# A change to a kernel

A Trainium2 kernel in raw Bass. Each change is traced through the code before it is run; then its result is given, and at the end why.

## The inputs

From the reference program:

~~~python
D_MODEL = 1024
BATCH = 1
SEQ = 2048
DEPTH = 1
DEC_BATCH = 8
DEC_SEQ = 4
PAST_LEN = 16384
PAGE_SIZE = 128
N_META = 16
D_MIX = D_MODEL
D_POOL = D_MIX // 2
D_REC = D_MIX - D_POOL
POOL_WINDOWS = (2, 4, 8, 16)
N_POOL_GROUPS = len(POOL_WINDOWS)
POOL_GROUP = D_POOL // N_POOL_GROUPS
POOL_BUF = max(POOL_WINDOWS) - 1
REC_HEAD_F = 128
N_REC_HEADS = D_REC // REC_HEAD_F
REC_HEAD_I = D_REC // N_REC_HEADS
REC_CHUNK = 64
D_FF = 2816
CONV_W = 3
D_IN = D_POOL + 4 * D_REC
EPS = 1e-6
kernel_name = 'hymba_pool_hgrn2_convffn_step'
_drawn_inputs = setup_inputs
def setup_inputs(seed: int = 0) -> dict:
    key = jax.random.key(seed)
    ks = jax.random.split(key, 21)
    nrm = lambda k, shape, s: jax.random.normal(k, shape, jnp.float32) * s
    return {
        'x_prompt': nrm(ks[0], (BATCH, SEQ, D_MODEL), 1.0),
        'x_sample': nrm(ks[1], (DEC_BATCH, DEC_SEQ, D_MODEL), 1.0),
        'state_pool': nrm(ks[2], (DEPTH, DEC_BATCH, POOL_BUF, D_POOL), 1.0),
        'state_rec': nrm(ks[3], (DEPTH, DEC_BATCH, N_REC_HEADS, REC_HEAD_F, REC_HEAD_I), 0.3),
        'state_conv': nrm(ks[4], (DEPTH, DEC_BATCH, CONV_W - 1, D_FF), 1.0),
        'meta_tokens': nrm(ks[5], (N_META, D_MODEL), 1.0),
        'norm1_g': 1.0 + nrm(ks[6], (DEPTH, D_MODEL), 0.02),
        'w_in': nrm(ks[7], (DEPTH, D_MODEL, D_IN), D_MODEL ** -0.5),
        'w_pool': nrm(ks[8], (DEPTH, N_POOL_GROUPS, POOL_GROUP, POOL_GROUP), POOL_GROUP ** -0.5),
        'pool_scale': 1.0 + nrm(ks[9], (DEPTH, D_POOL), 0.02),
        'lb_raw': nrm(ks[10], (DEPTH, D_REC), 0.1),
        'rec_norm_g': 1.0 + nrm(ks[11], (DEPTH, REC_HEAD_I), 0.02),
        'w_out': nrm(ks[12], (DEPTH, D_MIX, D_MODEL), D_MIX ** -0.5),
        'norm2_g': 1.0 + nrm(ks[13], (DEPTH, D_MODEL), 0.02),
        'w_a': nrm(ks[14], (DEPTH, D_MODEL, D_FF), D_MODEL ** -0.5),
        'w_b': nrm(ks[15], (DEPTH, D_MODEL, D_FF), D_MODEL ** -0.5),
        'conv_w': nrm(ks[16], (DEPTH, CONV_W, D_FF), CONV_W ** -0.5),
        'conv_b': nrm(ks[17], (DEPTH, D_FF), 0.01),
        'w_down': nrm(ks[18], (DEPTH, D_FF, D_MODEL), D_FF ** -0.5),
        'final_g': 1.0 + nrm(ks[19], (D_MODEL,), 0.02),
    }
def setup_inputs(seed=0):
    import zlib
    import numpy as np
    out = dict(_drawn_inputs(seed))
    spreads = {}
    factors = {'meta_tokens': 4.452,
     'pool_scale': 5.268,
     'rec_norm_g': 6.982,
     'norm2_g': 2.751,
     'conv_b': 8.0,
     'final_g': 2.843}
    for name, (base, spread) in spreads.items():
        noise = np.random.default_rng([zlib.crc32(name.encode()), seed]).standard_normal(out[name].shape)
        drawn = base * np.exp(spread * noise) if base else spread * noise
        out[name] = __import__('jax').numpy.asarray(drawn.astype(out[name].dtype))
    for name, factor in factors.items():
        out[name] = (out[name] * factor).astype(out[name].dtype)
    return out
~~~

## The kernel

This version passes the check below. Parts that the changes do not touch are left out, as marked.

~~~python
from contextlib import ExitStack, contextmanager
import numpy as np
import concourse.bass as bass
from concourse import mybir
F32 = mybir.dt.float32
F32R = mybir.dt.float32r
ALU = mybir.AluOpType
ACT = mybir.ActivationFunctionType
P = 128
D_MODEL = 1024
SEQ = 2048
DEC_BATCH = 8
# ... lines 13 to 22 left out
HEAD = N_META + SAMPLES
SEQS = 1 + DEC_BATCH
BLOCK = 512
BLOCKS = SEQ // BLOCK
TILES = BLOCK // P
WIDE = HEAD + BLOCK
CUT = HEAD + BLOCK // 2
FRONT, BACK = slice(0, CUT), slice(CUT, WIDE)
# ... lines 31 to 33 left out
UNITS = 96
U_F, U_Q, U_V, U_U, U_GATE, U_OUT, U_UP, U_DOWN = 0, 4, 8, 12, 16, 20, 28, 72
# ... lines 36 to 41 left out
FIRST_HALF_BANKS = (5, 6, 7, 4, 0)
# ... lines 43 to 54 left out
C_HMASK = C_RESET + WIDE
# ... lines 56 to 59 left out
def shape_tables():
# ... lines 61 to 68 left out
    reset = np.ones(WIDE, np.float32)
# ... lines 70 to 72 left out
    t[:, C_RESET:C_RESET + WIDE] = reset
# ... lines 74 to 85 left out
class Order:
    def __init__(self, engine, sem):
        self.engine, self.sem, self.base, self.n = engine, sem, 0, 0
    def mark(self, instruction):
        instruction.then_inc(self.sem, 1)
        self.n += 1
# ... lines 92 to 101 left out
def trunk_step(nc, x_prompt, x_sample, state_pool, state_rec, state_conv, meta_tokens, vectors, w_in, w_pool,
               w_out, w_a, w_b, w_down, final_g, tables,
               y_prompt, y_sample, pool_prompt, rec_prompt, conv_prompt, pool_sample, rec_sample, conv_sample):
    with ExitStack() as ctx:
        def sb(name, shape, dt=F32):
            return ctx.enter_context(nc.sbuf_tensor(name, shape, dt))
        def sem(name):
            return ctx.enter_context(nc.semaphore(name))
        h_hi = sb("h_hi", [P, KD, WIDE], F32R)
        h_lo = sb("h_lo", [P, KD, WIDE], F32R)
        x_tok = sb("x_tok", [P, TILES + 1, D_MODEL])
        with nc.sbuf_tensor("w_raw", [P, 4, 2, UNIT], F32) as w_raw:
            pass
        w_both = sb("w_both", [P, 4, 2, UNIT], F32R)
        w_lo = w_both[:, :, 0, :]
        w_hi = w_both[:, :, 1, :]
        w_split = nc.dram_tensor("w_split", [UNITS, P, 2 * UNIT], F32, kind="Internal").ap()
        with nc.sbuf_tensor("pooled", [P, HEADS, WIDE], F32) as pooled:
            pass
        act_hi = sb("act_hi", [P, 2, WIDE], F32R)
        act_lo = sb("act_lo", [P, 2, WIDE], F32R)
        tab = sb("tab", [P, C_END])
        vec = sb("vec", [P, V_END])
        wp = sb("wp", [P, HEADS, P])
        state = sb("state", [P, HEADS, P])
        conv_hist = sb("conv_hist", [P, FT, 2])
        u_hist = sb("u_hist", [P, HEADS, POOL_BUF])
        norms = sb("norms", [P, 4, TILES + 1])
        sumsq, var, rstd, rtmp = (norms[:, i, :] for i in range(4))
        osumsq = sb("osumsq", [P, TILES + 1, HEADS])
        ovar = sb("ovar", [P, (TILES + 1) * HEADS])
        orstd = sb("orstd", [P, (TILES + 1) * HEADS])
        ortmp = sb("ortmp", [P, (TILES + 1) * HEADS])
# ... lines 135 to 140 stand in the diff
        ident = tab[:, C_IDENT:C_IDENT + P]
        masks = tab[:, C_MASK:C_MASK + (1 + LEVELS) * P]
        reset = tab[:, C_RESET:C_RESET + WIDE]
        hmasks = tab[0:HEAD, C_HMASK:C_HMASK + (1 + HEAD_LEVELS) * HEAD]
        gain = [vec[:, V_N1:V_N1 + KD], vec[:, V_N2:V_N2 + KD]]
        def part(at, *shape):
# ... lines 147 to 161 left out
        q_t = part(0, HEADS, WIDE)
        k_t = part(2240, HEADS, WIDE)
        g_t = part(4480, HEADS, WIDE)
# ... lines 165 to 167 left out
        f_u = part(11840, 2, WIDE)
        f_low = part(12960, 2, WIDE)
        f_r = part(14080, 2, WIDE)
        f_one = part(19008, 2, WIDE)
        f_lb = part(20128, 2, WIDE)
# ... lines 173 to 197 left out
        acts = part(0, FT, WIDE)
# ... lines 199 to 209 left out
        w_hi_ready, w_ready, unit_done = sem("w_hi_ready"), sem("w_ready"), sem("unit_done")
# ... lines 211 to 218 left out
        hx_loaded, fg_loaded = sem("hx_loaded"), sem("fg_loaded")
        dve_order, act_order = sem("dve_order"), sem("act_order")
        setup_t, vec_ready, lb_exp, setup_done = sem("setup_t"), sem("vec_ready"), sem("lb_exp"), sem("setup_done")
        squared, hsquared, var_ready, guess_ready = sem("squared"), sem("hsquared"), sem("var_ready"), sem("guess_ready")
        xn_ready, hxn_ready, xt_done, hxt_done = sem("xn_ready"), sem("hxn_ready"), sem("xt_done"), sem("hxt_done")
# ... lines 224 to 230 stand in the diff
            sem("pooled_ready"), sem("pool_done"), sem("pool_hi"), sem("pool_taken"))
        pool_in_t, pool_in_taken, u_rows_t, u_rows_ready = (
            sem("pool_in_t"), sem("pool_in_taken"), sem("u_rows_t"), sem("u_rows_ready"))
        dec_ready, dec_exp, kd_ready, eg_ready, qe_ready, lv_ready = (
            sem("dec_ready"), sem("dec_exp"), sem("kd_ready"), sem("eg_ready"), sem("qe_ready"), sem("lv_ready"))
# ... lines 236 to 266 left out
        def win(w):
            return slice(w * P, (w + 1) * P)
        def main(t):
            return slice(HEAD + P * t, HEAD + P * (t + 1))
        def f_bank(head, hd):
            return 4 + head
        def two_banks(head):
            return f_bank(head, 1), head
# ... lines 275 to 278 left out
        def up_main(early, r, ab):
            front, back = up_banks(early, r, ab)
            if early:
                return [(ps[:, front, HEAD:CUT], slice(0, BLOCK // 2)), (ps[:, back, HEAD:CUT], slice(BLOCK // 2, BLOCK))]
            return [(ps[:, front:front + 2, HEAD:CUT], slice(0, BLOCK))]
# ... lines 284 to 301 left out
        def exponent(engine, b, h, i):
            g = g_t[:, h, HEAD:WIDE]
# ... lines 304 to 315 left out
        def _(sp):
# ... lines 317 to 321 left out
            def unit(b, slot, u, fours, dst, src, kept=None):
                if not (isinstance(b, int) and isinstance(u, int) and u < 4):
                    sp.wait_ge(unit_done, b * UNITS + u - 3)
                    if isinstance(b, int):
                        sp.wait_ge(split_stored[slot], 16 * fours)
                    elif isinstance(u, int) and u < 4:
                        sp.wait_ge(split_stored[slot], 16 * (UNITS // 4))
# ... lines 329 to 344 left out
            def body(b):
                for s in range(4):
                    unit(b, s, U_F + s, U_F // 4, raw(s, KD), w_in_t[:, :, 1024 + s * P:1024 + (s + 1) * P])
# ... lines 348 to 372 left out
                for n in range(2):
                    cols = slice(n * 512, (n + 1) * 512)
                    for j in range(2):
                        for s in range(4):
                            unit(b, s, U_DOWN + 12 * n + 4 * j + s, U_DOWN // 4 + 3 * n + j, raw(s, 2),
                                 wdown[:, 8 * j + 2 * s:8 * j + 2 * s + 2, cols])
# ... lines 379 to 389 left out
                    for s in range(4):
                        k = (16, 18, 20, 20)[s]
                        unit(b, s, U_DOWN + 12 * n + 8 + s, U_DOWN // 4 + 3 * n + 2, raw(s, 2), wdown[:, k:k + 2, cols])
# ... lines 393 to 411 left out
            for s in range(2, 4):
                keep(s, UNITS - 4 + s)
# ... lines 414 to 427 left out
        def _(pool):
# ... lines 429 to 445 left out
            for j in range(U_OUT // 4, UNITS // 4):
# ... lines 447 to 450 left out
        def _(pe):
# ... lines 452 to 455 left out
            def weights(b, u, s, fours):
                if isinstance(b, int):
                    pe.wait_ge(w_ready, u + 1)
                else:
                    pe.wait_ge(w_loaded[s], 16 * (UNITS // 4 * b + fours + 1))
            def wslot(s, k):
                return [w[:, s, :].rearrange("p (k n) -> p k n", k=k) for w in (w_hi, w_lo)]
            def features(s, out, cols):
                w = wslot(s, KD)
                for k in range(KD):
                    last = three(out, (w[0][:, k, :], w[1][:, k, :]), (h_hi[:, k, cols], h_lo[:, k, cols]),
# ... lines 467 to 506 left out
            def feature_tile(b, u, banks):
# ... lines 508 to 512 left out
                last.then_inc(unit_done, 1)
# ... lines 514 to 516 left out
            def token_tiles(b, u0, banks, hbank, hd, units=range(4)):
                for i in units:
                    weights(b, u0 + i, (u0 + i) % 4, (u0 + i) // 4)
                    w = wslot((u0 + i) % 4, 2)
                    for kk in range(2):
                        for t in range(TILES + hd):
                            cols = main(t) if t < TILES else slice(0, HEAD)
                            out = ps[:, banks[t], :] if t < TILES else ps[0:HEAD, hbank, :]
                            last = token_product(out, cols, 2 * i + kk, kk, w)
                    last.then_inc(unit_done, 1)
# ... lines 527 to 530 left out
            def out_by_token(b):
# ... lines 532 to 535 left out
                for i in range(2):
# ... lines 537 to 544 left out
                    last.then_inc(unit_done, 1)
                y_transposes(b, 0)
                pe.wait_ge(s_ready, 16 * b + 16)
                for i in range(2):
# ... lines 549 to 553 left out
                    last.then_inc(unit_done, 1)
# ... lines 555 to 562 left out
                for s in range(4):
                    for t in range(2, TILES):
                        last = product(s // 2, t, 2 + s % 2, s)
                    last.then_inc(unit_done, 1)
# ... lines 567 to 576 left out
            def first_out():
# ... lines 578 to 585 left out
                for i in range(2, 4):
                    for kk in range(2):
                        last = token_product(ps[0:HEAD, bank(0, TILES), :], slice(0, HEAD), 2 * i + kk, kk, wslot(i, 2))
                    last.then_inc(unit_done, 1)
            def first_out_and_norm():
                def product(t, i):
                    out, cols = (ps[:, FIRST_HALF_BANKS[t], :], main(t)) if t < TILES else (
                        ps[0:HEAD, FIRST_HALF_BANKS[t], :], slice(0, HEAD))
                    for kk in range(2):
                        last = token_product(out, cols, 2 * i + kk, kk, wslot(i, 2))
# ... lines 596 to 605 left out
                for i in range(4):
                    for t in range(2, TILES):
                        last = product(t, i)
                    last.then_inc(unit_done, 1)
# ... lines 610 to 618 left out
            def attention(b, hd):
                def scores(i):
                    h, w, n = i // TILES, i % TILES, 16 * b + i
                    if i == 0:
                        pe.wait_ge(g_ready, 4 * b + HEADS)
# ... lines 624 to 699 left out
            def pool_product(b, hd, g):
                pe.wait_ge(pooled_ready, 4 * b + g + 1)
                if hd:
                    pe.wait_ge(*((pool_taken, g) if g else (gate_taken, 4)))
                    nc.tensor.matmul(ps[:, 6, 0:CUT], wp[:, g, :], pooled[:, g, FRONT], start=True, stop=True)
                    nc.tensor.matmul(ps[:, 7, HEAD:CUT], wp[:, g, :], pooled[:, g, BACK], start=True,
# ... lines 706 to 711 left out
                nc.tensor.matmul(ps[:, 6 + g % 2, :], wp[:, g, :], pooled[:, g, HEAD:WIDE], start=True,
# ... lines 713 to 757 left out
                    pe.wait_ge(hof_ready, h + 1)
                    nc.tensor.transpose(ps[0:HEAD, 4, 0:P], o_feat, ident).then_inc(ho_done, 1)
            def body(b, hd):
                if not hd:
                    pe.wait_ge(h_ready, 2 * (8 * b + TILES))
# ... lines 763 to 768 stand in the diff
                        pe.wait_ge(x2_ready, 8 * b)
                    feature_tile(b, i, i % 4 if i >= 4 else f_bank(i, 0))
# ... lines 771 to 776 stand in the diff
                    pe.wait_ge(small_loaded, 16)
                    pe.wait_ge(pool_state_loaded, 16)
                    for g in range(HEADS):
                        last = nc.tensor.transpose(ps[:, 3, g * 120:(g + 1) * 120],
                                                   pool_rows[0:120, g * P:(g + 1) * P], ident[0:120, 0:120])
                    last.then_inc(pool_in_t, 1)
# ... lines 783 to 818 left out
            def up(b, hd):
                def first_pair():
                    n = 8 * b + 4
                    pe.wait_ge(h_ready, 2 * (n + 2))
                    for m in range(4):
                        r, ab = m // 2, m % 2
                        weights(b, U_UP + m, m, U_UP // 4)
                        features(m, ps[:, 2 * ab + r, 0:BLOCK // 2], slice(HEAD, HEAD + BLOCK // 2))
# ... lines 827 to 829 left out
                    for m in range(4):
                        features(m, ps[:, 2 * (m % 2) + m // 2, BLOCK // 2:BLOCK], slice(HEAD + BLOCK // 2, WIDE)).then_inc(
                            unit_done, 1)
                def pair(j):
                    for r in range(2):
# ... lines 835 to 838 left out
                        features(2 * r, ps[:, r, :], MAIN).then_inc(unit_done, 1)
                        weights(b, u + 1, 2 * r + 1, U_UP // 4 + j)
                        pe.wait_ge(act_ready, n - 1)
                        features(2 * r + 1, ps[:, 2 + r, :], MAIN).then_inc(unit_done, 1)
                def head_first():
# ... lines 844 to 848 left out
                    for m in range(4):
                        pe.wait_ge(w_ready, U_UP + m + 1)
                        high_features(m, ps[:, fronts[m], 0:CUT], FRONT)
# ... lines 852 to 855 left out
                    for m in range(4):
                        low_features(m, ps[:, fronts[m], 0:CUT], FRONT)
# ... lines 858 to 864 left out
                    for m in range(4):
                        if m == 3:
                            pe.wait_ge(hist_ready, 1)
                        high_features(m, ps[:, backs[m], HEAD:CUT], BACK)
                        pe.wait_ge(h_ready, 2 * (4 + TILES))
                        low_features(m, ps[:, backs[m], HEAD:CUT], BACK).then_inc(unit_done, 1)
                def head_pair(j):
                    for r in range(2):
# ... lines 873 to 876 left out
                        features_wide(2 * r, *up_banks(False, r, 0)).then_inc(unit_done, 1)
# ... lines 878 to 880 left out
                        features_wide(2 * r + 1, *up_banks(False, r, 1)).then_inc(unit_done, 1)
# ... lines 882 to 899 left out
            def down(b, hd):
                for n in range(2):
                    def ktile(i, kk, slot, wk, first, fin):
                        d = 2 * FT * b + FT * n + 2 * i + kk
                        pe.wait_ge(act_lo_ready, d + 1)
                        for t in range(TILES + hd):
                            if n and hd and first and t == 3:
                                pe.wait_ge(x2_ready, 8 * b + 2)
                            cols = main(t) if t < TILES else slice(0, HEAD)
                            out = ps[:, down_bank(n, t, hd), :] if t < TILES else ps[0:HEAD, down_bank(n, t, hd), :]
                            last = three(out, (act_hi[:, kk, cols], act_lo[:, kk, cols]),
                                         [w[:, slot, wk * 512:(wk + 1) * 512] for w in (w_hi, w_lo)], first, fin)
                        return last
                    def pair(i, slot, first):
                        weights(b, U_DOWN + 12 * n + i, slot, U_DOWN // 4 + 3 * n + i // 4)
                        ktile(i, 0, slot, 0, first, False).then_inc(act0_used, 1)
                        ktile(i, 1, slot, 1, False, False).then_inc(unit_done, 1)
# ... lines 917 to 937 left out
                    for kk in range(2):
                        weights(b, U_DOWN + 12 * n + 10 + kk, 2 + kk, U_DOWN // 4 + 3 * n + 2)
                        ktile(10, kk, 2 + kk, kk, False, kk == 1).then_inc(unit_done, 1)
            def first_gates():
# ... lines 942 to 948 left out
                for h in range(HEADS):
                    weights(0, U_F + h, h, U_F // 4)
                    high_features(h, ps[:, two_banks(h)[0], 0:CUT], FRONT)
# ... lines 952 to 955 left out
                for h in range(HEADS):
                    low_features(h, ps[:, two_banks(h)[0], 0:CUT], FRONT)
                pe.wait_ge(h_hi_ready, 2 * TILES)
                pe.wait_ge(t32_ready, 2 * TILES)
                for h in range(HEADS):
                    high_features(h, ps[:, two_banks(h)[1], HEAD:CUT], BACK)
                    pe.wait_ge(h_ready, 2 * TILES)
                    low_features(h, ps[:, two_banks(h)[1], HEAD:CUT], BACK).then_inc(unit_done, 1)
# ... lines 964 to 978 left out
        def _(act):
# ... lines 980 to 988 left out
            def root_guess(v, out, ready, value, signal):
                act.wait_ge(ready, value)
                own.mark(nc.scalar.activation(out, v, ACT.Ln))
                own.settle()
                nc.scalar.activation(out, out, ACT.Exp, scale=-0.5).then_inc(signal, 1)
# ... lines 994 to 1003 left out
            def decays(b, h, steps):
                for i in steps:
                    act.wait_ge(dec_ready, 8 * (4 * b + h) + i + 1)
                    nc.scalar.activation(dec[:, i % 2, :], dec[:, i % 2, :], ACT.Exp).then_inc(dec_exp, 1)
                    if i == LEVELS:
                        g = g_t[:, h, HEAD:WIDE]
# ... lines 1010 to 1045 left out
                                         accum_out=osumsq[0:HEAD, TILES, h:h + 1]).then_inc(ho_squared, 1)
                    if h + 1 < HEADS:
                        take_u(h + 1)
                head_states_out(HEADS - 1)
            def body(b, hd):
                lo = 0 if hd else HEAD
# ... lines 1052 to 1060 stand in the diff
                    nc.scalar.activation(l2, u, ACT.Ln, scale=lb[:, 0, h:h + 1], bias=one).then_inc(f_ln, 1)
                    own.settle()
                    nc.scalar.activation(r, l1, ACT.Exp, scale=-1.0).then_inc(f_exp, 1)
                for h in range(HEADS):
                    act.wait_ge(unit_done, UNITS * b + U_Q + h + 1)
                    if hd:
                        front, back = two_banks(h)
                        nc.scalar.activation(q_t[:, h, FRONT], ps[:, front, 0:CUT], ACT.Silu)
                        nc.scalar.activation(q_t[:, h, BACK], ps[:, back, HEAD:CUT], ACT.Silu).then_inc(q_taken, 1)
                    else:
                        nc.scalar.activation(q_t[:, h, HEAD:WIDE], ps[:, h, :], ACT.Silu).then_inc(q_taken, 1)
# ... lines 1072 to 1077 left out
                act.wait_ge(unit_done, UNITS * b + U_V + 4)
# ... lines 1079 to 1084 left out
                def take_gate(g):
                    act.wait_ge(unit_done, UNITS * b + U_GATE + g + 1)
                    act.wait_ge(eg_ready, 4 * b + g + 1)
                    if hd:
                        nc.scalar.copy(gate_t[:, g, FRONT], ps[:, 6, 0:CUT])
                        nc.scalar.copy(gate_t[:, g, BACK], ps[:, 7, HEAD:CUT]).then_inc(gate_taken, 1)
                    else:
                        nc.scalar.copy(gate_t[:, g, HEAD:WIDE], ps[:, 6 + g % 2, :]).then_inc(gate_taken, 1)
                def silu(g):
                    act.wait_ge(gate_taken, 4 * b + g + 1)
                    nc.scalar.activation(gate_t[:, g, lo:WIDE], gate_t[:, g, lo:WIDE], ACT.Silu).then_inc(gate_ready, 1)
                def take_u(g):
                    act.wait_ge(unit_done, UNITS * b + U_U + g + 1)
                    if g:
                        act.wait_ge(pooled_ready, 4 * b + g)
                    if hd:
# ... lines 1101 to 1105 left out
                        nc.scalar.copy(u_ext(hd)[:, POOL_BUF:POOL_BUF + BLOCK].rearrange("p (a n) -> p a n", a=2),
                                       ps[:, 6:8, HEAD:CUT]).then_inc(u_taken, 1)
                    else:
                        nc.scalar.copy(u_ext(hd)[:, POOL_BUF:POOL_BUF + BLOCK], ps[:, u_bank(g), :]).then_inc(u_taken, 1)
                def pool_high(g):
                    act.wait_ge(pool_done, 4 * b + g + 1)
                    sc = vec[:, V_SCALE + g:V_SCALE + g + 1]
                    if hd:
                        nc.scalar.activation(h_hi[:, g, FRONT], ps[:, 6, 0:CUT], ACT.Copy, scale=sc)
                        nc.scalar.activation(h_hi[:, g, BACK], ps[:, 7, HEAD:CUT], ACT.Copy, scale=sc).then_inc(pool_hi, 1)
                    else:
                        nc.scalar.activation(h_hi[:, g, HEAD:WIDE], ps[:, 6 + g % 2, :], ACT.Copy,
                                             scale=sc).then_inc(pool_hi, 1)
# ... lines 1119 to 1203 left out
                def up_take(j, r, early, ready, value):
                    ft = 2 * j + r
                    bias = vec[:, bass.ds(V_CONV_B + ft, 1)]
# ... lines 1207 to 1210 left out
                    if hd:
                        head_take(j, r, early, bias, w2)
                        return
                    nc.scalar.copy(a_ext[:, r, 2:2 + BLOCK], ps[:, r, :])
                    nc.scalar.activation(conv[:, r, :], ps[:, r, :], ACT.Identity, bias=bias, scale=w2).then_inc(
                        a_taken, 1)
                def head_take(j, r, early, bias, w2):
                    m = 2 * j + r
                    front = up_banks(early, r, 0)[0]
# ... lines 1220 to 1224 left out
                    own.mark(nc.scalar.copy(hae[:, 0, 2:2 + N_META], ps[:, front, 0:N_META]))
                    own.mark(nc.scalar.copy(hae[:, 1:SEQS, 2:2 + DEC_SEQ],
                                            ps[:, front, N_META:HEAD].rearrange("p (n t) -> p n t", t=DEC_SEQ)))
                    for piece, cols in up_main(early, r, 0):
                        nc.scalar.copy(like(a_ext[:, r, 2 + cols.start:2 + cols.stop], piece), piece)
                    own.settle()
                    nc.scalar.activation(hcv, hae[:, :, 2:2 + N_META], ACT.Identity, bias=bias, scale=w2).then_inc(
                        ha_taken, 1)
                    for piece, cols in up_main(early, r, 0):
                        last = nc.scalar.activation(like(conv[:, r, cols], piece), piece, ACT.Identity, bias=bias, scale=w2)
# ... lines 1235 to 1241 left out
                def up_tile(j, r, first):
                    up_take(j, r, first, unit_done, UNITS * b + U_UP + 4 * j + 2 * r + 1)
# ... lines 1244 to 1265 left out
                def split(n, i, kk, first):
                    u = UNITS * b + U_DOWN + 12 * n
                    if not first:
                        if kk == 0:
                            act.wait_ge(act0_used, 20 * b + 10 * n + i)
                        else:
                            act.wait_ge(unit_done, u + i)
                    elif n:
                        act.wait_ge(unit_done, u - 1 + kk)
# ... lines 1275 to 1279 left out
                    nc.scalar.copy(act_hi[:, kk, lo:WIDE],
                                   acts[:, bass.ds(2 * i + kk, 1), lo:WIDE].rearrange("p a b -> p (a b)")).then_inc(
# ... lines 1282 to 1328 left out
            def scaled(t):
                nc.scalar.activation(xn[:, t % 2, :], x_tok[:, t, :], ACT.Copy, scale=rstd[:, t:t + 1]).then_inc(xn_ready, 1)
# ... lines 1331 to 1339 left out
            nc.scalar.activation(lb[:, 0, :], lb[:, 0, :], ACT.Exp).then_inc(lb_exp, 1)
# ... lines 1341 to 1344 left out
            nc.scalar.activation(xn[0:HEAD, 0, :], x_tok[0:HEAD, TILES, :], ACT.Copy,
                                 scale=rstd[0:HEAD, TILES:TILES + 1]).then_inc(hxn_ready, 1)
# ... lines 1347 to 1378 left out
        def _(dve):
            own = Order(dve, dve_order)
            v = nc.vector
            def root(x, y, t, mean, ready, guess, gvalue, src, told=False):
                own.settle()
                v.tensor_scalar(x, src, mean, EPS, ALU.mult, ALU.add).then_inc(ready, 1)
                root_step(x, y, t, guess, gvalue, told)
            def root_step(x, y, t, guess, gvalue, told=False):
                dve.wait_ge(guess, gvalue)
                own.mark(v.tensor_tensor(t, y, y, ALU.mult))
                own.settle()
                own.mark(v.tensor_tensor(t, t, x, ALU.mult))
                own.settle()
                own.mark(v.tensor_scalar(t, t, -0.5, 1.5, ALU.mult, ALU.add))
# ... lines 1393 to 1395 left out
                else:
                    own.mark(v.tensor_tensor(y, y, t, ALU.mult))
# ... lines 1398 to 1446 left out
            def gate_bounds():
                dve.wait_ge(lb_exp, 1)
                own.mark(v.reciprocal(lb[:, 1, :], lb[:, 0, :]))
                own.settle()
                own.mark(v.tensor_tensor(lb[:, 3, :], lb[:, 0, :], lb[:, 1, :], ALU.mult))
                own.settle()
# ... lines 1453 to 1459 stand in the diff
                two = slice(2, TILES)
                dve.wait_ge(squared, 2)
                dve.wait_ge(hsquared, 1)
                root(var[:, :], rstd[:, :], rtmp[:, :], 1.0 / D_MODEL, first_var_ready, first_guess_ready, 1, sumsq[:, :],
                     True)
# ... lines 1465 to 1477 left out
            def residual_and_norm(b, hd):
                n = 8 * b + 4
                banks = FIRST_TOKEN_BANKS if hd else TOKEN_BANKS
                c = slice(512, 1024)
                if hd:
                    half_residual(0, 1, 0, U_OUT + 4, x1_ready, hx1_ready)
                    dve.wait_ge(hx1_product, 1)
                    v.tensor_tensor(x_tok[0:HEAD, TILES, c], x_tok[0:HEAD, TILES, c], ps[0:HEAD, FIRST_HALF_BANKS[TILES], :],
                                    ALU.add).then_inc(hx1_ready, 1)
                    one = slice(TILES, TILES + 1)
# ... lines 1488 to 1494 left out
                def add(t):
                    if hd:
                        v.tensor_tensor(x_tok[:, t, c], x_tok[:, t, c], ps[:, FIRST_HALF_BANKS[t], :], ALU.add).then_inc(
                            x1_ready, 1)
                    else:
                        x = x_tok[:, t, :].rearrange("p (n c) -> p n c", n=2)
                        v.tensor_tensor(x, x, ps[:, 2 * t:2 * t + 2, :], ALU.add).then_inc(x1_ready, 2)
                for t in range(2):
                    dve.wait_ge(x1_product, 2 * b + t + 1)
                    add(t)
                    one = slice(t, t + 1)
# ... lines 1506 to 1518 left out
                dve.wait_ge(unit_done, UNITS * b + U_OUT + 8)
                for t in range(2, TILES):
                    add(t)
                two = slice(2, TILES)
# ... lines 1523 to 1537 left out
                    rows(n, 1, x_tok, t, banks[t], False)
            def forget_gates(b, hd):
                lo = 0 if hd else HEAD
                c = slice(lo, WIDE)
                def clamp(h):
                    dve.wait_ge(unit_done, UNITS * b + U_F + h + 1)
# ... lines 1544 to 1551 stand in the diff
                    low = f_low[:, h % 2, c]
                    own.mark(v.scalar_tensor_tensor(out=low, in0=low, scalar=lb[:, 2, h:h + 1], in1=f_one[:, h % 2, c],
                                                    op0=ALU.mult, op1=ALU.subtract))
                    own.settle()
                    own.mark(v.tensor_tensor(low, low, f_lb[:, h % 2, c], ALU.add))
                    own.settle()
                    v.tensor_tensor_scan(g_t[:, h, c], reset[:, c], low, 0.0, ALU.mult, ALU.add).then_inc(g_ready, 1)
                def keys(h):
                    dve.wait_ge(f_exp, 4 * b + h + 1)
                    u, r, step = f_u[:, h % 2, c], f_r[:, h % 2, c], f_one[:, h % 2, c]
                    own.mark(v.scalar_tensor_tensor(out=step, in0=u, scalar=1.0, in1=r, op0=ALU.add, op1=ALU.mult))
                    own.settle()
                    own.mark(v.scalar_tensor_tensor(out=r, in0=step, scalar=-2.0, in1=r, op0=ALU.add, op1=ALU.mult))
                    own.settle()
                    own.mark(v.scalar_tensor_tensor(out=k_t[:, h, c], in0=u, scalar=f_rest[:, h:h + 1], in1=r,
# ... lines 1567 to 1569 left out
                for h in range(HEADS):
                    cumulate(h)
                    keys(h)
                    if h + 2 < HEADS:
                        own.settle()
                        dve.wait_ge(g_ready, 4 * b + h + 1)
                        clamp(h + 2)
                own.settle()
            def window_sums(src, bufs, size, g, dims):
                now, shift = src, 1
                for i in range(g + 1):
# ... lines 1581 to 1584 left out
                    own.mark(v.tensor_tensor(dims(nxt, start, size), dims(now, start, size),
                                             dims(now, start - shift, size - shift), ALU.add))
# ... lines 1587 to 1589 left out
            def pool_low(b, hd, g):
                dve.wait_ge(pool_hi, 4 * b + g + 1)
                sc = vec[:, V_SCALE + g:V_SCALE + g + 1]
                for p, cols in ((ps[:, 6, 0:CUT], FRONT), (ps[:, 7, HEAD:CUT], BACK)) if hd else (
                        (ps[:, 6 + g % 2, :], slice(HEAD, WIDE)),):
                    last = v.scalar_tensor_tensor(out=h_lo[:, g, cols], in0=p, scalar=sc,
                                                  in1=h_hi[:, g, cols].bitcast(F32), op0=ALU.mult, op1=ALU.subtract)
                last.then_inc(pool_taken, 1)
            def pool_group(b, hd, g, between=None):
                w = WINDOWS[g]
                if hd:
# ... lines 1601 to 1604 left out
                    own.mark(v.tensor_copy(
# ... lines 1606 to 1609 left out
                if hd:
                    own.mark(v.tensor_copy(u_hist[:, g, :], hu_ext[:, 0, EXT - POOL_BUF:EXT]))
# ... lines 1612 to 1617 left out
                    own.mark(v.tensor_tensor(s[:, 0, POOL_BUF:EXT], s[:, 0, POOL_BUF:EXT],
# ... lines 1619 to 1629 left out
                own.mark(v.tensor_copy(ue[:, 0:POOL_BUF], u_hist[:, g, :]))
                own.settle()
                own.mark(v.tensor_copy(u_hist[:, g, :], ue[:, BLOCK:BLOCK + POOL_BUF]))
                s = window_sums(ue, (u_sum[:, 0, :], u_sum[:, 1, :]), POOL_BUF + BLOCK, g, lambda t, a, z: t[:, a:z])
                v.scalar_tensor_tensor(out=pooled[:, g, HEAD:WIDE], in0=s[:, POOL_BUF:POOL_BUF + BLOCK],
                                       scalar=1.0 / w, in1=ue[:, POOL_BUF:POOL_BUF + BLOCK], op0=ALU.mult,
                                       op1=ALU.subtract).then_inc(pooled_ready, 1)
            def pool_states():
                dve.wait_ge(pool_in_t, 1)
                dve.wait_ge(g_ready, 4)
                own.mark(v.memset(hu_ext, 0.0))
                own.mark(v.memset(hu_sum[:, :, :], 0.0))
                own.settle()
                v.tensor_copy(pool_in, ps[:, 3, 0:480]).then_inc(pool_in_taken, 1)
            def head_clear():
                own.mark(v.memset(h_lv[:, :, :], 0.0))
                for d in h_dec:
                    own.mark(v.memset(d[:, :, :], 0.0))
# ... lines 1648 to 1679 left out
            def head_attention():
                dve.wait_ge(v_taken, 4)
                for h in range(HEADS):
# ... lines 1683 to 1692 left out
                    own.mark(v.tensor_tensor(ha_all[0:HEAD, :], ps[0:HEAD, 0, 0:(1 + HEAD_LEVELS) * HEAD], hmasks,
                                             ALU.mult))
                    own.settle()
                    v.tensor_reduce(ha_t[0:HEAD, :], ha_all[0:HEAD, :].rearrange("p (l t) -> p t l", t=HEAD),
                                    mybir.AxisListType.X, ALU.add).then_inc(hat_ready, 1)
# ... lines 1698 to 1705 left out
            def states_updated(h):
                dve.wait_ge(hs_done, h + 1)
                v.tensor_copy(state[:, h, :], ps[:, 1, 0:P])
                for n in range(DEC_BATCH):
                    c = N_META + n * DEC_SEQ + DEC_SEQ - 1
                    i = n + 1
                    last = v.scalar_tensor_tensor(out=s0[h % 2][:, n, :], in0=s0[h % 2][:, n, :],
                                                  scalar=h_dec[h % 2][:, 1, c:c + 1],
                                                  in1=ps[:, 1 + i // 4, (i % 4) * P:(i % 4 + 1) * P], op0=ALU.mult,
                                                  op1=ALU.add)
# ... lines 1716 to 1723 left out
            def operand(b, h, i):
                q, k = q_t[:, h, HEAD:WIDE], k_t[:, h, HEAD:WIDE]
# ... lines 1726 to 1743 left out
            def attention(b, hd):
                def masked(i):
# ... lines 1746 to 1752 left out
                    if hd:
                        if n:
                            dve.wait_ge(o_done, n)
                        v.tensor_tensor(a_sum, a_all[:, 0:4 * P], a_all[:, 4 * P:8 * P], ALU.add).then_inc(at_ready, 1)
                        return
                    own.mark(v.tensor_tensor(a_all[:, 0:4 * P], a_all[:, 0:4 * P], a_all[:, 4 * P:8 * P], ALU.add))
                    own.settle()
                    dve.wait_ge(o_done, n - 1 if i else n)
                    v.tensor_tensor(a_two[:, i % 2, :], a_all[:, 0:2 * P], a_all[:, 2 * P:4 * P], ALU.add).then_inc(
                        at_ready, 1)
                masked(0)
                for i in range(HEADS * TILES):
# ... lines 1765 to 1770 left out
                    v.scalar_tensor_tensor(out=state[:, h, :], in0=state[:, h, :], scalar=g_end[:, h, w:w + 1],
                                           in1=ps[:, 5, P:2 * P], op0=ALU.mult, op1=ALU.add).then_inc(s_ready, 1)
# ... lines 1773 to 1780 left out
            def mixer_output(b, hd):
# ... lines 1782 to 1787 left out
                for t in (list(range(TILES)) if not hd else [TILES] + list(range(TILES))):
                    rows = slice(0, P) if t < TILES else slice(0, HEAD)
# ... lines 1790 to 1815 left out
            def half_residual(b, hd, n, unit, ready, hready):
                c = slice(n * 512, (n + 1) * 512)
# ... lines 1818 to 1820 left out
                dve.wait_ge(unit_done, UNITS * b + unit)
                def to(t):
                    return bank(n, t) if ready is x1_ready else down_bank(n, t, hd)
                for t in range(TILES):
                    v.tensor_tensor(x_tok[:, t, c], x_tok[:, t, c], ps[:, to(t), :], ALU.add).then_inc(ready, 1)
                    if hd and t == 0:
                        v.tensor_tensor(x_tok[0:HEAD, TILES, c], x_tok[0:HEAD, TILES, c],
                                        ps[0:HEAD, to(TILES), :], ALU.add).then_inc(hready, 1)
            def up(b, hd):
                if hd:
                    own.mark(v.memset(ha_ext[:, :, :], 0.0))
                    dve.wait_ge(conv_in_t, 1)
                    own.mark(v.tensor_copy(conv_in[:, :, :], ps[:, 7, 0:FT * 16].rearrange("p (f n) -> p f n", f=FT)))
                    own.settle()
                def tile(j, r, first, last=False):
# ... lines 1836 to 1839 left out
                    if hd:
# ... lines 1841 to 1847 left out
                        own.mark(v.tensor_copy(conv_hist[:, bass.ds(ft, 1), :], hae[:, 0:1, N_META:N_META + 2]))
                        v.tensor_copy(conv_out[:, bass.ds(ft, 1), :].rearrange("p a (n r) -> p (a n) r", r=2),
                                      hae[:, 1:SEQS, DEC_SEQ:DEC_SEQ + 2])
                        own.mark(v.scalar_tensor_tensor(out=hcv, in0=hae[:, :, 1:1 + N_META], scalar=w1, in1=hcv,
                                                        op0=ALU.mult, op1=ALU.add))
                        own.settle()
                        v.scalar_tensor_tensor(out=hcv, in0=hae[:, :, 0:N_META], scalar=w0, in1=hcv,
                                               op0=ALU.mult, op1=ALU.add).then_inc(hconv_ready, 1)
                    ae, cv = a_ext[:, r, :], conv[:, r, :]
                    own.mark(v.tensor_copy(ae[:, 0:2], conv_hist[:, bass.ds(ft, 1), :].rearrange("p a b -> p (a b)")))
                    own.settle()
                    dve.wait_ge(a_taken, n + 1)
                    own.mark(v.scalar_tensor_tensor(out=cv, in0=ae[:, 1:1 + BLOCK], scalar=w1, in1=cv, op0=ALU.mult,
                                                    op1=ALU.add))
                    own.settle()
                    v.scalar_tensor_tensor(out=cv, in0=ae[:, 0:BLOCK], scalar=w0, in1=cv, op0=ALU.mult,
                                           op1=ALU.add).then_inc(conv_ready, 1)
# ... lines 1865 to 1868 left out
                    dve.wait_ge(unit_done, UNITS * b + U_UP + 4 * j + 2 * r + 2)
                    if hd:
                        front = up_banks(first, r, 1)[0]
                        dve.wait_ge(hgelu_ready, n + 1)
                        v.tensor_tensor(acts[:, bass.ds(ft, 1), 0:N_META], hcv[:, 0:1, :],
                                        ps[:, front:front + 1, 0:N_META], ALU.mult)
                        v.tensor_tensor(
                            acts[:, bass.ds(ft, 1), N_META:HEAD].rearrange("p a (n t) -> p (a n) t", t=DEC_SEQ),
                            hcv[:, 1:SEQS, 0:DEC_SEQ],
                            ps[:, front, N_META:HEAD].rearrange("p (n t) -> p n t", t=DEC_SEQ),
                            ALU.mult).then_inc(hb_taken, 1)
                    dve.wait_ge(gelu_ready, n + 1)
                    for piece, cols in up_main(first, r, 1) if hd else [(ps[:, 2 + r, :], slice(0, BLOCK))]:
                        end = v.tensor_tensor(
                            like(acts[:, bass.ds(ft, 1), HEAD + cols.start:HEAD + cols.stop].rearrange("p a b -> p (a b)"),
                                 piece), like(gelu[:, r, cols], piece), piece, ALU.mult)
# ... lines 1885 to 1892 left out
            def down_low(b, hd, n, i):
                lo = 0 if hd else HEAD
                for kk in range(2):
                    dve.wait_ge(act_hi_ready, 2 * FT * b + FT * n + 2 * i + kk + 1)
                    v.tensor_tensor(act_lo[:, kk, lo:WIDE],
                                    acts[:, bass.ds(2 * i + kk, 1), lo:WIDE].rearrange("p a b -> p (a b)"),
                                    act_hi[:, kk, lo:WIDE].bitcast(F32), ALU.subtract).then_inc(act_lo_ready, 1)
            def down(b, hd):
# ... lines 1901 to 1907 left out
                v.tensor_scalar(var[:, :], sumsq[:, :], 1.0 / D_MODEL, EPS, ALU.mult, ALU.add).then_inc(var_ready, 1)
# ... lines 1909 to 1936 left out
            def body(b, hd):
                forget_gates(b, hd)
                dve.wait_ge(g_ready, 4 * b + HEADS)
# ... lines 1940 to 1946 left out
                    head_attention()
                    dve.wait_ge(pooled_ready, HEADS)
                attention(b, hd)
                mixer_output(b, hd)
                residual_and_norm(b, hd)
# ... lines 1952 to 1957 stand in the diff
            dve.wait_ge(setup_t, 1)
            own.mark(v.tensor_copy(vec[:, :], ps[:, 7, 0:V_END]))
            own.settle()
            raw = vec[:, V_LB:V_LB + HEADS]
            own.mark(v.tensor_copy(lb[:, 3, :], raw))
            own.settle()
            v.tensor_tensor(lb[:, 0, :], raw, lb[:, 3, :], ALU.subtract).then_inc(vec_ready, 1)
# ... lines 1965 to 1995 left out
~~~

## The check

Each version is built for the chip and then run in the instruction-level simulator with its race detector on. The run must end, and the outputs must be finite and agree with the reference within bounds. A version can fail by a data race, a semaphore race, a deadlock, NaN or inf, wrong values, a read of memory that it has not written, or a refusal by the build. The simulator fills memory that was never written with NaN and refuses most reads of bytes that still belong to an earlier tile.

## Change 1, to the kernel above

~~~diff
--- before.py
+++ after.py
@@ -135,6 +135,7 @@
         lb = sb("lb", [P, 4, HEADS])
         f_rest = lb[:, 3, :]
         o_junk = sb("o_junk", [P, P])
+        below = sb("below", [P, 1])[:, :]
         g_end = sb("g_end", [P, HEADS, TILES])
         arena = sb("arena", [P, 24956])
         ps = ctx.enter_context(nc.psum_tensor("ps", [P, 8, 512], F32))
@@ -224,7 +225,7 @@
         t32_ready, ht32_ready, h_hi_ready, hh_hi_ready = (
             sem("t32_ready"), sem("ht32_ready"), sem("h_hi_ready"), sem("hh_hi_ready"))
         h_ready, hh_ready = sem("h_ready"), sem("hh_ready")
-        f_taken, f_exp, f_ln, g_ready = sem("f_taken"), sem("f_exp"), sem("f_ln"), sem("g_ready")
+        f_taken, f_low_taken, f_exp, f_ln, g_ready = sem("f_taken"), sem("f_low_taken"), sem("f_exp"), sem("f_ln"), sem("g_ready")
         q_taken, u_taken, v_taken = sem("q_taken"), sem("u_taken"), sem("v_taken")
         gate_taken, gate_ready, yg_ready, hyg_ready = sem("gate_taken"), sem("gate_ready"), sem("yg_ready"), sem("hyg_ready")
         pooled_ready, pool_done, pool_hi, pool_taken = (
@@ -763,6 +764,7 @@
                 for i in range(4 if hd else 0, 8):
                     if hd:
                         pe.wait_ge(f_taken, i - 3)
+                        pe.wait_ge(f_low_taken, i - 3)
                         feature_tile(b, i, two_banks(i - 4))
                         continue
                     if i == 1:
@@ -771,6 +773,7 @@
                 if hd:
                     pe.wait_ge(q_taken, 3)
                 pe.wait_ge(f_taken, 4 * b + 4)
+                pe.wait_ge(f_low_taken, 4 * b + 4)
                 token_tiles(b, U_V, [v_bank(t, hd) for t in range(TILES)], v_bank(TILES, 1), hd)
                 pe.wait_ge(q_taken, 4 * b + 4)
                 if hd:
@@ -1052,9 +1055,15 @@
                 one = tab[:, C_RESET + 1:C_RESET + 2]
                 for h in range(HEADS):
                     u, r, l1, l2 = (t[:, h % 2, lo:WIDE] for t in (f_u, f_r, f_one, f_lb))
-                    act.wait_ge(f_taken, 4 * b + h + 1)
+                    act.wait_ge(unit_done, UNITS * b + U_F + h + 1)
                     if h >= 2:
                         act.wait_ge(g_ready, 4 * b + h - 1)
+                    front, back = two_banks(h)
+                    for z, cols in ((ps[:, front, 0:CUT], FRONT), (ps[:, back, HEAD:CUT], BACK)) if hd else (
+                            (ps[:, f_bank(h, hd), :], slice(HEAD, WIDE)),):
+                        last = nc.scalar.activation(f_low[:, h % 2, cols], z, ACT.Relu, scale=-1.0, bias=below)
+                    last.then_inc(f_low_taken, 1)
+                    act.wait_ge(f_taken, 4 * b + h + 1)
                     own.mark(nc.scalar.activation(u, u, ACT.Exp, scale=-1.0))
                     own.settle()
                     own.mark(nc.scalar.activation(l1, u, ACT.Ln, bias=one))
@@ -1453,7 +1462,7 @@
                 own.mark(v.tensor_tensor(lb[:, 0, :], lb[:, 3, :], lb[:, 3, :], ALU.subtract))
                 own.settle()
                 own.mark(v.tensor_scalar(lb[:, 1, :], lb[:, 0, :], -1.0, 1.0, ALU.mult, ALU.add))
-                own.mark(v.tensor_scalar(lb[:, 2, :], lb[:, 0, :], 0.0, None, ALU.is_le))
+                own.mark(v.tensor_scalar(lb[:, 2, :], lb[:, 0, :], 0.0, -1.0, ALU.is_le, ALU.mult))
                 own.settle()
                 v.tensor_scalar(f_rest, lb[:, 1, :], -1.0, None, ALU.mult).then_inc(setup_done, 1)
             def first_norm():
@@ -1544,8 +1553,7 @@
                     front, back = two_banks(h)
                     for z, cols in ((ps[:, front, 0:CUT], FRONT), (ps[:, back, HEAD:CUT], BACK)) if hd else (
                             (ps[:, f_bank(h, hd), :], slice(HEAD, WIDE)),):
-                        v.tensor_scalar(f_u[:, h % 2, cols], z, -40.0, None, ALU.max)
-                        last = v.tensor_scalar(f_low[:, h % 2, cols], z, 40.0, 0.0, ALU.add, ALU.min)
+                        last = v.tensor_scalar(f_u[:, h % 2, cols], z, -40.0, None, ALU.max)
                     last.then_inc(f_taken, 1)
                 def cumulate(h):
                     dve.wait_ge(f_ln, 4 * b + h + 1)
@@ -1952,6 +1960,7 @@
                 up(b, hd)
                 down(b, hd)
                 final_norm(b, hd)
+            v.memset(below, -40.0)
             v.memset(sumsq[:, :], 1.0).then_inc(sums_cleared, 1)
             v.memset(osumsq[:, :, :], 1.0).then_inc(sums_cleared, 1)
             dve.wait_ge(sums_cleared, 2)
~~~

### Trace

1. The hunks, in order.
- a. New SBUF tensor `below`, [P, 1] fp32.
- b. New semaphore `f_low_taken`.
- c. PE, head block, i = 4..7: adds `pe.wait_ge(f_low_taken, i - 3)` before `feature_tile(b, i, two_banks(i - 4))`.
- d. PE: adds `pe.wait_ge(f_low_taken, 4 * b + 4)` before the V `token_tiles`.
- e. ACT: the first wait becomes `unit_done >= UNITS*b + U_F + h + 1`. A new Relu reads the PSUM gate banks with bias `below`, writes `f_low[:, h % 2, cols]` and increments `f_low_taken`. The `f_taken` wait moves below the Relu.
- f. DVE: `lb[:, 2, :]` becomes `(lb0 <= 0) * -1`.
- g. DVE `clamp`: the write of `f_low` goes; `f_taken` now rides on the `f_u` write.
- h. DVE: `v.memset(below, -40.0)` at the start, with no increment.

2. Values. The old `f_low` is min(z + 40, 0). The new one is relu(-z - 40) = max(-(z + 40), 0) = -min(z + 40, 0). `cumulate` computes `low * lb[:, 2, h] - f_one`. The scalar was 1 or 0 and is now -1 or -0. The product of the two negations equals the old product. For z = -50: old -10 × 1, new 10 × -1. No other printed line reads `lb[:, 2, :]`. The arithmetic is unchanged.

3. Legality and space. `below` itself is 4 bytes per partition; the total cannot be formed from the printed lines. A [P, 1] fp32 SBUF bias with an immediate scale and a PSUM input is an ordinary ACTIVATE. The shapes match: `ps[:, front, 0:CUT]` against FRONT is CUT columns, `ps[:, back, HEAD:CUT]` against BACK is 256 columns each. The Trainium skill, "ScalarE: Activation LUTs", lists relu among the functions present in every table set, so no set is missing it.

4. Is `below` written before the first Relu reads it? On DVE the memset is followed by two memsets that increment `sums_cleared`, then `dve.wait_ge(sums_cleared, 2)`. Later comes `.then_inc(vec_ready, 1)`. ACT runs `activation(lb[:, 0, :], ..., ACT.Exp).then_inc(lb_exp, 1)` on data that the `vec_ready` instruction writes. The first Relu also waits on `unit_done >= 1`, which PE raises after `h_ready` and `h_hi_ready`. The ACT wait lines and the producers of those semaphores are left out. The memset carries no increment of its own, so its order relies on later DVE increments. This is a possible weakness, not a shown fault.

5. Counts of `f_low_taken`. One increment per head, so 4 per block, the same as `f_taken`. Block 0, i = 4..7 waits for 1, 2, 3, 4. The V wait needs 4 at b = 0, 8 at b = 1, 16 at b = 3. Only ACT increments it, in loop order, so each value has one meaning.

6. Deadlock? ACT at head h waits on `unit_done >= 96b + h + 1`, from PE gate units that do not wait on `f_low_taken` of the same block. For h = 2 it waits on `g_ready >= 4b + 1`, from `cumulate(0)`, which needs `f_ln >= 4b + 1` from ACT's h = 0. Then `f_taken >= 4b + 3` comes from `clamp(2)`, which DVE issues after `keys(0)`, needing `f_exp >= 4b + 1`, also from h = 0. For h = 3 the same chain runs with head 1. PE's Q tile i = 7 waits for the Relu of h = 3, and ACT's Q loop follows its gate loop. No cycle forms.

7. Reuse of `f_low` slots within a block. The Relu of h = 2 overwrites slot 0 after `g_ready >= 4b + 1`, the increment on the scan that last reads slot 0. The Relu of h = 3 waits for `4b + 2`, the scan on slot 1. The reader `cumulate(h)` waits on `f_ln`, raised by an ACT instruction after the Relu. Between them stand `own.mark(... Exp)` and `own.settle()`. The write-after-read is closed by the `g_ready` line.

8. Reuse of `f_low` across phases. `part(12960, 2, WIDE)` lies in `arena`; with WIDE = 560 it spans words 12960 to 14079. `acts` spans 0 to 22 × 560 = 12320 and misses it. The old writer was DVE, which followed its own previous block in program order. The new writer for h = 0, 1 is ACT, gated only by `unit_done` before the `f_taken` wait. For b ≥ 1 PE starts behind `h_ready >= 2 * (8b + 4)`. The other tenants of that range are in left-out lines, so the question stays open.

9. PE overwriting the gate banks. In block 0, `two_banks(h)` gives (4, 0), (5, 1), (6, 2), (7, 3), and Q tile i = 4 + h rewrites the same pair after both `f_taken` and `f_low_taken` reach h + 1. For b ≥ 1 the gates sit in banks 4..7, Q tiles go to `i % 4` = 0..3, and the V tiles wait for both semaphores at 4b + 4. Both readers are covered against PE.

10. ACT against DVE on the gate banks. Block 0, h = 0. DVE `clamp(0)`: `dve.wait_ge(unit_done, 1)`, then `v.tensor_scalar(f_u[...], z, -40.0, None, ALU.max)` on `ps[:, 4, 0:CUT]` and on `ps[:, 0, HEAD:CUT]`. ACT: `act.wait_ge(unit_done, 1)`, then the Relu on `ps[:, 4, 0:CUT]` and `ps[:, 0, HEAD:CUT]`. Both read all 128 partitions, in the same bank order, released by the same semaphore value.

11. Does anything order the two? `act.wait_ge(f_taken, 4 * b + h + 1)` now stands after the Relu. `clamp` has no wait on `f_low_taken`. For h = 0 and 1 the `g_ready` wait is skipped. For h = 2 ACT waits for `g_ready >= 4b + 1`, and DVE waits for the same value, `dve.wait_ge(g_ready, 4 * b + h + 1)` at h = 0, just before `clamp(2)`; banks 6 and 2 are again unordered. For h = 3 it is banks 7 and 3 behind `g_ready >= 4b + 2`. At b = 3, h = 0 both engines wait for `unit_done >= 289` and read bank 4. Before the change DVE alone read these banks in this phase.

12. Is read against read a fault? The Trainium skill, "PSUM — Partial Sum Buffer", states that two engines on the same bank and quadrant at once raise a collision error, a ScalarE read with a VectorE read included, and that colliding reads return wrong data. The check counts a PSUM bank conflict as a data race. The pair in step 10 is such a conflict, and no semaphore orders it on any schedule.

13. Weighing. Values, counts, liveness and the PE side close. The open points of steps 4 and 8 are only possible, and both would also be data races. The missing order of steps 10 to 12 is certain from the printed lines and is met at block 0, head 0, bank 4. The forecast is a data race reported as a PSUM bank conflict between the new ScalarE Relu and the VectorE clamp. The remaining chance of a pass rests on the detector not flagging two reads of one bank.

Verdict before the run: it fails with a data race (chance of passing: 14 in 100).

### Result

The version failed with a data race.

~~~text
PsumBankConflict: PSUM bank conflict (core 0): Activation READ(ps) and the earlier DVE READ(ps) both use PSUM bank 4, partitions 0-31, and nothing orders them: the earlier instruction is DVE instruction #41 and engine Activation is only synchronized with DVE instructions through #40.
Prior Instruction I-9101 : DVE TensorScalarPtr wait:S[unit_done]>=1 out=[dt.float32@arena_set+11840:[[24956, 128], [1, 304]]] in=[dt.float32@ps_set+2048:[[4096, 128], [1, 304]], -40] op0=AluOpType.max reverse0=False op1=AluOpType.bypass reverse1=False apply_transpose=False is_tensor_scalar_addr=False is_scalar_tensor_tensor=False is_tensor_tensor_scan=False negate_second_output=False 
Current Instruction I-7065 : ACT Activation wait:S[unit_done]>=1 out=[dt.float32@arena_set+12960:[[24956, 128], [1, 304]]] in=[dt.float32@ps_set+2048:[[4096, 128], [1, 304]], dt.float32@below_set:[[1, 128], [1, 1]], -1, 0] func=ActivationFunctionType.Relu 
~~~

## Trying a fix

Steps 10 to 12 found this fault. Prior I-9101 is the `clamp(0)` maximum and current I-7065 the new Relu; each reads bank 4 after `unit_done>=1`. Activation is synchronized only through DVE #40, while the read is #41. The repair must put `f_taken` before the Relu.

~~~diff
--- before.py
+++ after.py
@@ -1057,4 +1057,5 @@
                     u, r, l1, l2 = (t[:, h % 2, lo:WIDE] for t in (f_u, f_r, f_one, f_lb))
                     act.wait_ge(unit_done, UNITS * b + U_F + h + 1)
+                    act.wait_ge(f_taken, 4 * b + h + 1)
                     if h >= 2:
                         act.wait_ge(g_ready, 4 * b + h - 1)
@@ -1064,5 +1065,4 @@
                         last = nc.scalar.activation(f_low[:, h % 2, cols], z, ACT.Relu, scale=-1.0, bias=below)
                     last.then_inc(f_low_taken, 1)
-                    act.wait_ge(f_taken, 4 * b + h + 1)
                     own.mark(nc.scalar.activation(u, u, ACT.Exp, scale=-1.0))
                     own.settle()
~~~

`f_taken` rides on the last read in `clamp(h)`, so both of a head's banks are free of VectorE before the Relu, in every block. It also orders the `below` memset and earlier VectorE work before the Relu. `clamp` never waits for `f_low_taken`, so no cycle forms, and no count or space changes. The remaining risk is another tenant of the `f_low` range in left-out lines, which seems small. Chance of passing: 88 in 100.

The patched version passed the check.

The run confirms that `f_taken` ahead of the Relu orders the two readers; the patched version was not run on a chip. It cures the fault and keeps the ScalarE Relu, giving up its overlap with the same head's `clamp` and with the VectorE work issued before that `clamp`. "The repair must put `f_taken` before the Relu" is too strong: a wait on `f_low_taken` ahead of the reads in `clamp` would order them too. The kept `unit_done` wait is implied by `f_taken`.

## Why change 1 failed

The rule comes from the Trainium skill, "PSUM — Partial Sum Buffer": two engines may not use one bank × quadrant at once, even when both only read. Before the change, `clamp` on DVE alone read the gate banks in this phase.

A chip would be harmed where the reads overlap: the skill page gives status 1004 and wrong read data (not run on a chip).

The trace in hindsight. Steps 10 to 12 decided it, and they hold.

Step 4 rested on left-out lines. The message shows ACT synchronized with DVE through #40, which likely covers the early `below` memset, and the patched version keeps that memset unchanged.

Step 8 also rested on left-out lines and stays unsettled for the failing version, which stopped in block 0. In the patched version the Relu follows `f_taken` as well as `unit_done`, so it comes after VectorE's earlier work, and that run passed.

The doubt of step 13 is settled: the detector flags two reads of one bank.

To carry over. When a second engine begins to read a PSUM bank × quadrant that another engine still reads, check that some wait, direct or through a chain, orders one read after the other has completed. A shared wait on the producer does not order the two readers, and two reads of one bank × quadrant at once are a collision.
